# A change to a kernel

A Trainium2 kernel in Tile. Each change is traced through the code before it is run; then its result is given, and at the end why.

## The inputs

From the reference program:

~~~python
D_MODEL = 1024
BATCH = 1
SEQ = 2048
DEPTH = 1
DEC_BATCH = 1
DEC_SEQ = 256
PAST_LEN = 128
HEAD_DIM = 64
M_HEADS = 8
M_WIDTH = M_HEADS * HEAD_DIM
A_HEADS = 8
A_KV_HEADS = 2
A_WIDTH = A_HEADS * HEAD_DIM
KV_WIDTH = A_KV_HEADS * HEAD_DIM
MIX_WIDTH = M_WIDTH + A_WIDTH
N_GATES = 4 * M_HEADS
IN_COLS = 4 * M_WIDTH + N_GATES + A_WIDTH + 2 * KV_WIDTH
D_FF = 2816
CONV_W = 3
GRID_W = 64
CHUNK = 64
Q_BLOCK = 128
ROPE_THETA = 10000.0
EPS = 1e-6
kernel_name = "hybrid_mlstm_gqa_convffn_encoder"
_drawn_inputs = setup_inputs
def setup_inputs(seed: int = 0) -> dict:
    key = jax.random.key(seed)
    ks = jax.random.split(key, 20)
    nrm = jax.random.normal
    f32 = jnp.float32
    forget_bias = jnp.tile(jnp.linspace(3.0, 6.0, M_HEADS, dtype=f32), 2)
    b_gates = jnp.concatenate([
        0.1 * nrm(ks[0], (DEPTH, 2 * M_HEADS), f32),
        forget_bias[None] + 0.1 * nrm(ks[1], (DEPTH, 2 * M_HEADS), f32),
    ], axis=-1)
    conv_center = jnp.array([0.0, 1.0, 0.0], f32).reshape(1, 3, 1)
    return {
        "x_prompt": nrm(ks[2], (BATCH, SEQ, D_MODEL), f32),
        "x_sample": nrm(ks[3], (DEC_BATCH, DEC_SEQ, D_MODEL), f32),
        "w_in": nrm(ks[4], (DEPTH, D_MODEL, IN_COLS), f32) * D_MODEL ** -0.5,
        "b_gates": b_gates,
        "mh_norm_w": 1.0 + 0.05 * nrm(ks[5], (DEPTH, M_WIDTH), f32),
        "q_norm_w": 1.0 + 0.05 * nrm(ks[6], (DEPTH, HEAD_DIM), f32),
        "k_norm_w": 1.0 + 0.05 * nrm(ks[7], (DEPTH, HEAD_DIM), f32),
        "w_out": nrm(ks[8], (DEPTH, MIX_WIDTH, D_MODEL), f32) * MIX_WIDTH ** -0.5,
        "norm1_w": 1.0 + 0.05 * nrm(ks[9], (DEPTH, D_MODEL), f32),
        "norm2_w": 1.0 + 0.05 * nrm(ks[10], (DEPTH, D_MODEL), f32),
        "w_up": nrm(ks[11], (DEPTH, D_MODEL, 2 * D_FF), f32) * D_MODEL ** -0.5,
        "conv_w": conv_center + 0.3 * nrm(ks[12], (DEPTH, CONV_W, 2 * D_FF), f32),
        "conv_b": 0.01 * nrm(ks[13], (DEPTH, 2 * D_FF), f32),
        "w_down": nrm(ks[14], (DEPTH, D_FF, D_MODEL), f32) * D_FF ** -0.5,
        "final_norm_w": 1.0 + 0.05 * nrm(ks[15], (D_MODEL,), f32),
    }
def setup_inputs(seed=0):
    import zlib
    import numpy as np
    out = dict(_drawn_inputs(seed))
    spreads = {}
    factors = {'q_norm_w': 8.0, 'k_norm_w': 8.0, 'conv_b': 7.639, 'mh_norm_w': 3.215}
    for name, (base, spread) in spreads.items():
        noise = np.random.default_rng([zlib.crc32(name.encode()), seed]).standard_normal(out[name].shape)
        drawn = base * np.exp(spread * noise) if base else spread * noise
        out[name] = __import__('jax').numpy.asarray(drawn.astype(out[name].dtype))
    for name, factor in factors.items():
        out[name] = (out[name] * factor).astype(out[name].dtype)
    return out
~~~

## The kernel

This version passes the check below. Parts that the changes do not touch are left out, as marked.

~~~python
from contextlib import ExitStack
import numpy as np
import concourse.bass as bass
import concourse.tile as tile
from concourse import mybir
from concourse.masks import make_identity
F32 = mybir.dt.float32
F32R = mybir.dt.float32r
AF = mybir.ActivationFunctionType
ALU = mybir.AluOpType
AX = mybir.AxisListType
PSUM = bass.MemoryType.PSUM
DRAM = bass.MemoryType.DRAM
P = 128
D = 1024
NCC = D // P
T1, T2 = 2048, 256
T = T1 + T2
NT = T // P
NT1 = T1 // P
HD = 64
FF = 2816
NFC = FF // P
EPS = 1e-6
NEG = -1e30
ACOL = 2048
MPRI = 2000
STORE = "sync"
SCB = 4
MB = 2
MJ = 1
BLK = 768
BT = 256
NB = T // BT
NTB = 8
CX = 8
WU = 5
NX0 = 2
NPC = 1
WSTEP = 2
MXE = 4
LASTP = 3
OW3 = 3
OTB = 3
MXB = 8
LAGO = 2
AB = 3
NH = 386
NW = 2 * NH + 1
DT = (0, 2 * NH, 2 * NH + BLK, T)
APRI = 1000
WB = 8
RST = 512
QZB = 2
RWM = 4
S1B = 2
DMB = 3
KWB = 2
CSTEP = 1
# ... lines 60 to 66 stand in the diff
PB = 4
PEB = 3
XB = 6
PLAG = 2
ZT = 3
SG = 3
RS = 2
TP = 4
V, G = "vector", "gpsimd"
P0 = ((V, G),) * 4
P1 = ((V, G),) * 7
# ... lines 78 to 83 stand in the diff
    pass
def rstd_of(g, pool, ms, n, name):
    nc = g.nc
    r = pool.tile([P, n], F32, tag="rstd", name=name)
    nc.gpsimd.tensor_scalar(r, ms, EPS, None, ALU.add)
    nc.gpsimd.tensor_tensor(r, r, g.mhalf[:, 0:n], ALU.pow)
    return r
def split(g, hi, lo, src, r, col=None):
    nc = g.nc
    nc.sync.dma_start(r, src)
    nc.scalar.activation(hi, r, AF.Copy, scale=1.0 if col is None else col)
    if col is None:
        nc.vector.tensor_tensor(lo, r, f32(hi), ALU.subtract)
    else:
        nc.vector.scalar_tensor_tensor(lo, r, col, f32(hi), ALU.mult, ALU.subtract)
def load_split(g, hi, lo, src, pool, name, step, col=None, bufs=2):
    n = src.shape[-1]
    for k in range(0, n, step):
        r = pool.tile([P, step], F32, tag="raw", name=f"{name}_{k}", bufs=bufs)
        split(g, hi[:, k:k + step], lo[:, k:k + step], src[:, k:k + step], r, col)
def rstd_bc(g, sp, pp, sqs, n, ptag, name, bufs=1):
    nc = g.nc
    k = n // P
    ps = pp.tile([P, 512], F32, tag=ptag, name="rs_" + name, bufs=bufs)
    for t in range(k):
        for i, sq in enumerate(sqs):
            nc.tensor.matmul(ps[:, 504 + 2 * t:506 + 2 * t], sq[:, t * P:(t + 1) * P], g.ones, start=i == 0,
                             stop=i == len(sqs) - 1)
    r = sp.tile([P, 4], F32, tag="rcol", name="rcol_" + name)[:, 0:k]
    nc.vector.tensor_scalar(r, ps[:, 504:504 + 2 * k].rearrange("p (t o) -> p t o", o=2)[:, :, 0], EPS, None, ALU.add)
    nc.gpsimd.tensor_tensor(r, r, g.mhalf[:, 0:k], ALU.pow)
    for t in range(k):
        nc.tensor.matmul(ps[:, t * P:(t + 1) * P], r[:, t:t + 1].to_broadcast([P, P]), g.ident, start=True, stop=True)
    return ps[:, 0:n]
def phase_a(g, tc, sw, st_x, after_x, after_mm, after_pj):
    nc = g.nc
    with ExitStack() as st:
        sp = st.enter_context(tc.tile_pool(name="a_s", bufs=2, reuse_waits="tile"))
        cp = st.enter_context(tc.tile_pool(name="a_c", bufs=1, reuse_waits="tile"))
        pp = st.enter_context(tc.tile_pool(name="a_p", bufs=2, space=PSUM, reuse_waits="tile"))
        st_f = st.enter_context(ExitStack())
        wp = st_f.enter_context(tc.tile_pool(name="a_w", bufs=1, reuse_waits="tile"))
        sf = st_f.enter_context(tc.tile_pool(name="a_f", bufs=2, reuse_waits="tile"))
        st_j = st.enter_context(ExitStack())
        pj_ = st_j.enter_context(tc.tile_pool(name="a_j", bufs=2, space=PSUM, reuse_waits="tile"))
        sx = st_x.enter_context(tc.tile_pool(name="a_x", bufs=2, side="right", reuse_waits="tile"))
        pp.tile([P, 2, P], F32R, tag="pk", name="place_pk")
        qkw = cp.tile([P, 2, HD], F32, name="qkw")
        rot = cp.tile([P, 2, HD], F32, name="rot")
        tab = cp.tile([P, NT1, 2, 2, HD], F32, name="tab")
        bgb = cp.tile([P, 32], F32, name="bgb")
        gps = [cp.tile([P, 2, 64], F32, name=f"gp{k}") for k in range(3)]
        ws = [wp.tile([P, 2, 800], F32R, name=f"w_a{c}") for c in range(NCC)]
        nTs = {}
        order = list(range(NT1, NT)) + list(range(NT1))
        first = [sw.tile([P, D], F32, tag="w", name=f"first{k}", bufs=WB) for k in range(8)]
        xw = [first[k].rearrange("p (c t) -> p c t", c=NCC) for k in range(NX0)]
        def front(i):
            b, c0 = i // 2, (i % 2) * P
            nT = nTs[i] = sf.tile([P, NCC, 2, P], F32R, tag="nT", name=f"n1T{i}", bufs=3)
            n = order.index(i)
            x = xw[n] if n < NX0 else sx.tile([P, NCC, P], F32, tag="x", name=f"x{i}", bufs=3)
            nc.sync.dma_start(x, g.xT[b, :, :, c0:c0 + P])
            xq = sx.tile([P, NCC, P], F32, tag="xq", name=f"xq{i}", bufs=2)
            nc.scalar.activation(xq, x, AF.Square, scale=1.0 / 32.0)
            sq = sf.tile([P, P], F32, tag="sq", name=f"sq{i}")
            if n == 0:
                nc.vector.tensor_reduce(sq, xq.rearrange("p c t -> p t c"), AX.X, ALU.add)
            else:
                for k in (4, 2):
                    nc.gpsimd.tensor_tensor(xq[:, 0:k], xq[:, 0:k], xq[:, k:2 * k], ALU.add)
                nc.gpsimd.tensor_tensor(sq, xq[:, 0], xq[:, 1], ALU.add)
            r = rstd_bc(g, sf, pp if n else pj_, [sq], P, "rs" if n else "pj", f"a{i}", bufs=2)
            nc.vector.tensor_tensor(x, x, r.unsqueeze(1).to_broadcast([P, NCC, P]), ALU.mult)
            nc.scalar.activation(nT[:, :, 0, :], x, AF.Copy)
            nc.vector.tensor_tensor(nT[:, :, 1, :], x, f32(nT[:, :, 0, :]), ALU.subtract)
            g.st.dma_start(g.n1_d[b, :, :, :, c0:c0 + P], f32(nT))
        def weights(cs):
            for c in cs:
                r = first[NX0 + c] if NX0 + c < 8 else sx.tile([P, D], F32, tag="x", name=f"ra{c}", bufs=3)
                split(g, ws[c][:, 0, :], ws[c][:, 1, :], g.w_a[c], r[:, 0:800], g.n1w[:, c:c + 1])
        def tables():
            nc.sync.dma_start(bgb, g.b_gates.to_broadcast([P, 32]))
            for n in (slice(0, 4), slice(4, NT1)):
# ... lines 168 to 177 left out
            for t in (qkw, rot):
                nc.vector.tensor_scalar(t[:, 0, :], t[:, 0, :], 0.125, None, ALU.mult)
        def tables2(n):
            eng = nc.vector if n.start < TDVE else nc.gpsimd
            for a in (1, 0):
                for r, t in enumerate((qkw, rot)):
                    eng.tensor_tensor(tab[:, n, a, r, :], tab[:, n, 0, r, :],
                                            t[:, a:a + 1, :].to_broadcast([P, n.stop - n.start, HD]), ALU.mult)
        def mm(*tiles):
            pjs = [pj_.tile([P, 1024], F32, tag="pj", name=f"pj{i}", bufs=2) for i in tiles]
            cols = ((0, 512), (512, 800))
            if tiles[0] == order[0]:
                steps = [(t, z, c) for c in range(NCC) for t in range(len(tiles)) for z in cols]
            else:
                steps = [(0, z, c) for z in cols for c in range(NCC)]
            for t, (c0, c1), c in steps:
                for k, (a, b) in enumerate(((0, 0), (0, 1), (1, 0))):
                    nc.tensor.matmul(pjs[t][:, c0:c1], nTs[tiles[t]][:, c, a, :], ws[c][:, b, c0:c1],
                                     start=(c == 0 and k == 0), stop=(c == NCC - 1 and k == 2))
            for i in tiles:
                nTs.pop(i)
            return pjs
        def post1(i, pj):
            qk = sp.tile([P, 10, HD], F32, tag="qk", name=f"qk{i}")
            nc.scalar.activation(qk, pj[:, 0:640].rearrange("p (h d) -> p h d", d=HD), AF.Copy)
            v = sp.tile([P, 2, 2, HD], F32R, tag="v", name=f"v{i}", bufs=2)
            pv = pj[:, 640:768].rearrange("p (h d) -> p h d", d=HD)
            nc.scalar.activation(v[:, :, 0], pv, AF.Copy)
            nc.vector.tensor_tensor(v[:, :, 1], pv, f32(v[:, :, 0]), ALU.subtract)
            nc.scalar.dma_start(g.v_d[:, :, i].rearrange("g p a d -> p g a d"), f32(v))
            gt = g.gtm[:, i]
            nc.vector.tensor_tensor(gt, pj[:, 768:800].rearrange("p (a k) -> p a k", a=2),
                                    bgb.rearrange("p (a k) -> p a k", a=2), ALU.add)
            xh = sp.tile([P, 10, HD], F32, tag="xh", name=f"xh{i}", bufs=1)
            nc.scalar.activation(xh, qk, AF.Square, scale=0.125)
# ... lines 213 to 217 left out
            t1 = sp.tile([P, 10, HD], F32, tag="t1", name=f"t1_{i}")
            t2 = sp.tile([P, 10, HD], F32, tag="t2", name=f"t2_{i}", bufs=1)
# ... lines 220 to 238 left out
        def gates(i0, n):
            f = g.gtm[:, i0:i0 + n, 1, :]
            t4 = sp.tile([P, 4, 4, 16], F32, tag="t4", name=f"t4_{i0}", bufs=1)
# ... lines 242 to 298 left out
def gate_math(g, tc):
# ... lines 300 to 302 left out
    for (c0, c1) in SEGS:
# ... lines 304 to 307 left out
    with ExitStack() as st:
        sp = st.enter_context(tc.tile_pool(name="g_s", bufs=1, side="right", reuse_waits="tile"))
        pp = st.enter_context(tc.tile_pool(name="g_p", bufs=1, space=PSUM, side="right", reuse_waits="tile"))
# ... lines 311 to 319 left out
        end = (select("e_last", [[0, P]], -(P - 1), 1), select("e_first", [[0, P]], 0, -1))
# ... lines 321 to 338 left out
        nm = sp.tile([P, 2, NT, 8], F32, name="nm")
        nc.vector.tensor_tensor(nm, b.rearrange("p n b h -> p b n h"), mt, ALU.subtract)
        pe = []
        for d in range(2):
            pe.append(pp.tile([P, 2, NT, 8], F32, tag="pb" if d else "pt", name=f"pe{d}"))
# ... lines 344 to 348 left out
        for d in range(2):
            nc.vector.tensor_copy(nml[:, d], pe[d][:, 1])
            for (c0, c1) in SEGS:
                dst, src = (slice(c0 + 1, c1), slice(c0, c1 - 1))[::1 - 2 * d]
# ... lines 353 to 359 left out
        nc.scalar.activation(tok(3), mt, AF.Exp, scale=-1.0)
# ... lines 361 to 378 left out
def attention(g, tc, s1, s2, pp):
    nc = g.nc
    sp = s1
# ... lines 382 to 388 left out
    def load_kv(grp, k0, k1, after=None):
# ... lines 390 to 392 left out
        sp = s2 if n == NT1 else s1
# ... lines 394 to 439 left out
        s.nm = "%d_%d" % s.qs[0][0:2]
# ... lines 441 to 452 left out
    def maxstep(s):
        t, z0 = s.todo.pop(0)
        w = min(512, s.nk * P - z0 * 512)
        ps = pp.tile([P, 512], F32, tag="sc", name=f"px{s.nm}_{t}_{z0}")
# ... lines 457 to 469 left out
    def scores(s, kp):
# ... lines 471 to 473 left out
        for z in range(2):
            ps = pp.tile([P, 512], F32, tag="sc", name=f"ps{s.nm}_{kp}_{z}")
# ... lines 476 to 551 left out
def mlstm(g, tc, s1, sp, sw, sn, pj_, pm):
# ... lines 553 to 559 left out
    def weights(p):
# ... lines 561 to 568 left out
        for i in range(NT):
            s.C.append(sp.tile([P, 2, 65], F32, tag="C", name=f"C{p}_{i}", bufs=NT))
        for b in range(NB):
            s.kT.append(s1.tile([P, BT], F32, tag="kT", name=f"mkT{p}_{b}", bufs=NB))
            s.qb.append(s1.tile([P, 2, 2, P], F32, tag="qb", name=f"qb{p}_{b}", bufs=NB))
            s.va.append(s1.tile([P, 2, 2, 65], F32, tag="va", name=f"va{p}_{b}", bufs=NB))
# ... lines 575 to 581 left out
        nm = f"{s.p}_{b}"
# ... lines 583 to 605 left out
        nm = f"{s.p}_{b}"
# ... lines 607 to 636 left out
        nm = f"{s.p}_{b}"
# ... lines 638 to 648 left out
    def upd(s, i):
        nm = f"{s.p}_{i}"
        kw = s.kw.pop(i)
        pu = pm.tile([P, 2, 130], F32, tag="m", name="mu" + nm)
        lo, hi = SEGS[0] if i < NT1 else SEGS[1]
# ... lines 654 to 662 left out
        for (c0, c1) in SEGS:
# ... lines 664 to 669 left out
    def out_a(s, i):
        nm = f"{s.p}_{i}"
# ... lines 672 to 675 left out
        for d in range(2):
# ... lines 677 to 679 left out
            for h in range(2):
                nc.scalar.activation(o.dm[:, d, h], o.dm[:, d, h], AF.Exp,
                                     bias=tm[:, i, 0, d, 2 * s.p + h:2 * s.p + h + 1])
# ... lines 683 to 688 left out
    def out_b(s, i, o):
        nm = f"{s.p}_{i}"
# ... lines 691 to 701 left out
        o.s1 = sp.tile([P, 2, 2, 65], F32, tag="s1", name="s1" + nm, bufs=S1B)
        nc.vector.tensor_tensor(o.s1, pI.rearrange("p h d e -> p d h e"),
                                tm[:, i, 2, :, s.hs].unsqueeze(3).to_broadcast([P, 2, 2, 65]), ALU.mult)
    def out_c(s, i, o):
        nm = f"{s.p}_{i}"
        s1 = o.s1
# ... lines 708 to 727 left out
    def out_d(s, i, o):
        nm = f"{s.p}_{i}"
# ... lines 730 to 732 left out
        if s.p < LASTP:
            nc.scalar.activation(mx, pT, AF.Copy, scale=mhw[:, s.p:s.p + 1])
        else:
            nc.vector.tensor_tensor(mx, pT, s.og[i // 2][:, (i % 2) * P:(i % 2) * P + P], ALU.mult)
# ... lines 737 to 752 left out
    def out_steps(s):
        os_ = {}
        s.og = {}
        for i in range(NT + DLAG):
            if s.p == LASTP and i % 2 == 0 and i < NT:
                proj_qo(s, i // 2)
            if DLAG <= i:
                with tc.high_priority(offset=MPRI):
                    out_d(s, i - DLAG, os_.pop(i - DLAG))
# ... lines 762 to 772 left out
    for p in range(4):
        with tc.high_priority(offset=MPRI):
            recur(s)
        outs = out_steps(s)
        if p < 3:
            s2 = weights(p + 1)
            ps = proj_steps(s2)
            for _ in range(4):
                yield next(outs)
            while True:
                a, b = next(outs, None), next(ps, None)
                if a is None and b is None:
# ... lines 785 to 787 left out
        else:
            yield from outs
def phase_c(g, sn, sp, pp, wps):
# ... lines 791 to 793 left out
    def weights(c):
        wo.append([wps[c // 4].tile([P, 2, 512], F32R, tag="w", name=f"wo{c}_{k}", bufs=WB) for k in range(2)])
        for k, w in enumerate(wo[c]):
            t = sp.tile([P, 512], F32, tag="x", name=f"ro{c}_{k}", bufs=CX)
            split(g, w[:, 0, :], w[:, 1, :], g.w_out[0, c * P:c * P + P, 512 * k:512 * k + 512], t)
    def loads(b):
        mx = []
        x = [sp.tile([P, 2, BT], F32, tag="x", name=f"cx{b}_{z}", bufs=CX) for z in range(4)]
        for z in range(4):
            for o in range(2):
                c = 2 * z + o
                if b % 2:
                    m = sp.tile([P, 2, BT], F32R, tag="mx", name=f"cmx{b}_{c}", bufs=MXB)
                else:
                    m = sn.tile([P, 2, BT], F32R, tag="nT", name=f"cmx{b}_{c}", bufs=NTB)
                nc.sync.dma_start(f32(m[:, 1]), g.mix_d[b, :, c])
                nc.scalar.activation(m[:, 0], f32(m[:, 1]), AF.Copy)
                nc.vector.tensor_tensor(m[:, 1], f32(m[:, 1]), f32(m[:, 0]), ALU.subtract)
                mx.append(m)
# ... lines 813 to 815 left out
    def mm(b, z, mx):
        po = pp.tile([P, 2, BT], F32, tag="po", name=f"po{b}_{z}")
        for o in range(2):
            n = slice(((2 * z + o) % 4) * P, ((2 * z + o) % 4 + 1) * P)
            for c in range(NCC):
                for k, (a, h) in enumerate(((0, 0), (0, 1), (1, 0))):
                    nc.tensor.matmul(po[:, o], wo[c][z // 2][:, a, n], mx[c][:, h, :],
                                     start=(c == 0 and k == 0), stop=(c == NCC - 1 and k == 2))
        return po
    def post(b, z, x, po, acc):
        nc.vector.tensor_tensor(x[z], po, x[z], ALU.add)
        g.st.dma_start(g.x1_d[b, :, 2 * z:2 * z + 2], x[z])
        q = acc if z == 0 else sp.tile([P, 2, BT], F32, tag="sq", name=f"csq{b}_{z}", bufs=1)
        nc.scalar.activation(q, x[z], AF.Square, scale=1.0 / 32.0)
        if z:
            nc.gpsimd.tensor_tensor(acc, acc, q, ALU.add)
    def tail(b, x, acc):
        nc.gpsimd.tensor_tensor(acc[:, 0], acc[:, 0], acc[:, 1], ALU.add)
        r = rstd_bc(g, sp, pp, [acc[:, 0]], BT, "r", f"c{b}")
        for z in range(4):
            for o in range(2):
                nc.vector.scalar_tensor_tensor(x[z][:, o], x[z][:, o], g.n2w[:, 2 * z + o:2 * z + o + 1],
                                               r, ALU.mult, ALU.mult)
            g.st.dma_start(g.n2_d[:, 2 * z:2 * z + 2, b * BT:(b + 1) * BT], x[z])
        g.normed.add(b)
    for c in range(NCC):
        weights(c)
        if c % WSTEP == WSTEP - 1:
            yield None
    prev = None
    for b in range(NB):
        yield 2 * b
        x, mx = loads(b)
        for z in range(4):
            po = mm(b, z, mx)
            if z == 0:
                if prev is not None:
                    tail(*prev)
                acc = sp.tile([P, 2, BT], F32, tag="acc", name=f"cacc{b}", bufs=1)
            post(b, z, x, po, acc)
            if z < 3:
                yield None
        prev = (b, x, acc)
    g.c_end = lambda: tail(*prev)
OPS = ("11", "21", "t2", "t1", "t3", "22", "t4")
EARLY, LATE = OPS[:3], OPS[3:]
def n2_ops(pool, b, which):
    return {k: pool.tile([P, NCC // 2, 2, NH], F32R, tag="n" + k, name=f"n{k}_{b}", bufs=1) for k in which}
def n2_load(g, ops, b, k, engs=("vector", "vector")):
    nc = g.nc
    n = (DT[b + 1] - DT[b]) // 2
    if k[0] == "t":
        i, h = SUMS[k]
        src = g.n2t_d[b, i, :, :, h]
    else:
        t = DT[b] + n * (int(k[1]) - 1)
        src = g.n2_d[:, NCC // 2 * (int(k[0]) - 1):, t:t + n]
    for z in range(0, NCC // 2, 2):
        hi, lo = (ops[k][:, z:z + 2, a, 0:n] for a in range(2))
        nc.sync.dma_start(f32(lo), src[:, z:z + 2, 0:n])
        nc.scalar.activation(hi, f32(lo), AF.Copy)
        getattr(nc, engs[z // 2]).tensor_tensor(lo, f32(lo), f32(hi), ALU.subtract)
SUMS = {"t1": (0, 0), "t3": (0, 1), "t4": (1, 0), "t2": (1, 1)}
def n2_sums(g, pool, b, c, engs=("gpsimd",) * 4):
    nc = g.nc
    n = (DT[b + 1] - DT[b]) // 2
    rs = []
    for k in range(2):
        r = pool.tile([P, D], F32, tag="raw", name=f"rn{b}_{c}_{k}", bufs=RW)[:, 0:2 * n].rearrange("p (h t) -> p h t", h=2)
        nc.sync.dma_start(r, g.n2_d[:, c + NCC // 2 * k, DT[b]:DT[b + 1]].rearrange("p (h t) -> p h t", h=2))
        rs.append(r)
    (b11, b12), (b21, b22) = ((r[:, 0], r[:, 1]) for r in rs)
    for eng, (o, p, q) in zip(engs, ((b11, b12, b11), (b12, b22, b12), (b22, b22, b11), (b21, b21, b22))):
# ... lines 889 to 922 stand in the diff
            nc.scalar.activation(o, p, AF.Copy)
        def add(o, p, q):
# ... lines 925 to 1098 stand in the diff
    g.nc = nc
    g.st = getattr(nc, STORE)
    g.__dict__.update(aps)
    with ExitStack() as st:
        dp = st.enter_context(tc.tile_pool(name="dram", bufs=1, space=DRAM))
        kp = st.enter_context(tc.tile_pool(name="konst", bufs=1))
        def pool(stack, name, **kw):
            return stack.enter_context(tc.tile_pool(name=name, reuse_waits="tile", **kw))
        def dram(name, shape):
            setattr(g, name, dp.tile(shape, F32, name=name))
        dram("n1_d", [NB, P, NCC, 2, BT])
        dram("n2_d", [P, NCC, T])
# ... lines 1111 to 1116 stand in the diff
        dram("nm_d", [NT, 16, P])
        dram("og_d", [4, NB, P, 2, P])
        g.ident = kp.tile([P, P], F32, name="ident")
        make_identity(nc, g.ident)
        g.identr = kp.tile([P, P], F32R, name="identr")
        nc.vector.tensor_copy(g.identr, g.ident)
        g.mhalf = kp.tile([P, 16], F32, name="mhalf")
        nc.gpsimd.memset(g.mhalf, -0.5)
        g.ones = kp.tile([P, 2], F32, name="ones")
        nc.gpsimd.memset(g.ones, 1.0)
        nw = kp.tile([P, 3, NCC], F32, name="nw")
        nc.sync.dma_start(nw, g.norms)
        g.n1w, g.n2w, g.fw = (nw[:, k] for k in range(3))
        s_wo = st.enter_context(ExitStack())
        with ExitStack() as s2:
            ab = pool(s2, "ab", bufs=1)
            g.tm = ab.tile([P, NT, 4, 2, 8], F32, name="tm")
            g.dec = ab.tile([P, 4, 2, NT], F32, name="dec")
            sw = pool(s_wo, "m_w", bufs=1, side="right")
            g.raw = pool(s_wo, "m_r", bufs=2, side="right")
            s_m = s2.enter_context(ExitStack())
            with ExitStack() as s3:
                rp = pool(s3, "rowp", bufs=1)
                g.rows = rp.tile([40, 2, T], F32, name="rows")
                g.gtm = rp.tile([P, NT, 2, 16], F32, name="gtm")
                def after_x():
                    g.sn = pool(s_wo, "m_n", bufs=1, side="right")
                def after_mm():
                    g.sm = pool(s_m, "m_s", bufs=2, side="right")
                def after_pj():
                    g.pj = pool(s_m, "m_j", bufs=MJ, space=PSUM, side="right")
                phase_a(g, tc, sw, s3.enter_context(ExitStack()), after_x, after_mm, after_pj)
                gate_math(g, tc)
            sm2 = pool(s_m, "m_o", bufs=2, side="right")
            pm = pool(s_m, "m_p", bufs=MB, space=PSUM, side="right")
            sk = pool(s2, "b_k", bufs=1)
            sa = pool(s2, "b_s", bufs=2)
            pa = pool(s2, "b_p", bufs=SCB, space=PSUM)
            def after_m():
# ... lines 1156 to 1158 left out
                pc = pool(s_wo, "c_p", bufs=2, space=PSUM, side="right")
                return phase_c(g, g.sn, sc, pc, (sw, swo))
            rest = run_both(g, tc, attention(g, tc, sa, sk, pa), mlstm(g, tc, g.sm, sm2, sw, g.sn, g.pj, pm), after_m)
        with ExitStack() as s2:
            s1 = pool(s2, "d_1", bufs=2)
            pd = pool(s2, "d_u", bufs=2, space=PSUM)
            ops = n2_ops(s1, 0, EARLY)
            todo = [lambda c=c: n2_sums(g, s1, 0, c) for c in range(NCC // 2)]
            todo[TP:TP] = [lambda k=k: n2_load(g, ops, 0, k) for k in EARLY[:2]]
            todo += [lambda: n2_load(g, ops, 0, EARLY[2])]
            for _ in rest:
                if todo and g.normed >= {t // BT for t in range(DT[1])}:
# ... lines 1171 to 1175 left out
            first = [up_start(g, s1, pd, ops, 0, NFC)]
            g.c_end()
            s_wo.close()
            phase_d(g, tc, s1, pd, ops, first)
        for n in list(aps):
            if n.startswith("dbg_"):
                nc.sync.dma_start(aps[n], getattr(g, n[4:])[:])
def run_both(g, tc, a, m, after_m):
    na = 32 * (8 * 2.2 + 1) + 4 * 3.2
    nm = (NT * 6 + 1) + 2 * (NT * 8.7 + 4) + (NT * 5.7 + 4) + NT * OW3
# ... lines 1186 to 1188 left out
    while da is not None or dm is not None:
        if dm is not None and (da is None or dm * na < LEAD * da * nm):
            s = next(m, None)
            dm = None if s is None else dm + s
            if dm is None:
                c = after_m()
                tile_c = next(c)
        else:
            for _ in range(CSTEP):
                if c is not None and (tile_c is None or tile_c in g.mixed):
                    tile_c = next(c, NT)
            if c is not None and APRI:
# ... lines 1201 to 1204 left out
            da = None if s is None else da + s
    return c
def rope_table():
    row = np.repeat(np.arange(T1 // 64, dtype=np.float32), 64)
    col = np.tile(np.arange(64, dtype=np.float32), T1 // 64)
# ... lines 1210 to 1214 left out
_OUTS = [("yT", (NCC, P, T))]
def layout(inputs):
    x = np.concatenate([inputs["x_prompt"][0], inputs["x_sample"][0]], axis=0)
    w_in = inputs["w_in"][0]
    def col(v):
        return v.reshape(-1, P).T
    w_m = w_in[:, :ACOL].reshape(NCC, P, 4, 4, P).transpose(3, 0, 1, 2, 4)
    w_m = np.concatenate([w_m[:LASTP], w_m[LASTP:][:, :, :, [1, 2, 0, 3]]], axis=0)
    arrays = {
        "xT": x.reshape(NB, BT, NCC, P).transpose(0, 3, 2, 1),
        "w_a": np.concatenate([w_in[:, ACOL + 32:ACOL + 800], w_in[:, ACOL:ACOL + 32]], axis=1).reshape(NCC, P, 800),
        "w_m": w_m.reshape(4, NCC, P, 512),
        "w_up": inputs["w_up"][0].reshape(NCC, P, 2 * NFC, P).transpose(2, 1, 0, 3),
        "conv": np.stack([col(inputs["conv_w"][0, k]) for k in range(3)] + [col(inputs["conv_b"][0])], axis=1),
# ... lines 1229 to 1232 left out
    for n in ("b_gates", "q_norm_w", "k_norm_w", "w_out", "w_down"):
# ... lines 1234 to 1250 left out
~~~

## The check

Each version is built for the chip and then run in the instruction-level simulator with its race detector on. The run must end, and the outputs must be finite and agree with the reference within bounds. A version can fail by a data race, a semaphore race, a deadlock, NaN or inf, wrong values, a read of memory that it has not written, or a refusal by the build. The simulator fills memory that was never written with NaN and refuses most reads of bytes that still belong to an earlier tile. Tile gives a tile its slot at its first write; tiles of one tag take their slots in the order in which the code first writes them, while other ready work may be reordered; a deadlock over slots is found when the kernel is built. The race detector takes semaphore waits and drains, with what follows from them, as order. Queue order serves between TensorE's matmuls and transposes, except in the row-tile case below; on another engine it does not order a compute instruction's write after an earlier compute instruction's read, whatever the distance. It also counts as data races, when nothing orders them, two engines on one PSUM bank and 32-partition quadrant, reads included; two matmuls from different row tiles of one tiling mode into one bank and quadrant; and two Pool instructions in which different Q7 cores both read or both write the same 16 partitions, the cores being counted from each operand's start partition. A wait on an engine's compute instruction covers its earlier compute instructions. Most reads of SBUF or PSUM bytes last written under another tensor's name are refused, padding included.

## Change 1, to the kernel above

~~~diff
--- before.py
+++ after.py
@@ -60,7 +60,7 @@
 TDVE = 6
 LEAD = 1.3
 WD = 4
-YB = 3
+YB = 4
 UB = 3
 RW = 4
 PO = 4
@@ -78,6 +78,13 @@
 LOP = ()
 DLAG = 6
 SEGS = ((0, NT1), (NT1, NT))
+ND = T // BLK
+NG = NFC // 2
+TMB = 3
+ACB = 1
+SQB = 2
+WSD = ("t2", "t3", "t1", "22")
+DOPS = ("11", "21", "22", "t1", "t2", "t3", "t4")
 def f32(ap):
     return ap.bitcast(F32)
 class Ctx:
@@ -889,34 +896,54 @@
         getattr(nc, eng).tensor_tensor(o, p, q, ALU.subtract)
     for k in range(2):
         g.st.dma_start(g.n2t_d[b, k, :, c, :, 0:n], rs[k])
+def w_sums(g, s1, a11, a12, a21, a22, dst, nm):
+    nc = g.nc
+    t1, t2, t4 = (s1.tile([P, D // 2], F32, tag="tmp", name=f"tw{k}_{nm}", bufs=TMB) for k in (1, 2, 4))
+    for k, o, p, q, op in ((2, t1, a21, a22, ALU.add), (0, t2, t1, a11, ALU.subtract),
+                           (1, a21, a11, a21, ALU.subtract), (3, t4, a12, t2, ALU.subtract)):
+        nc.gpsimd.tensor_tensor(o, p, q, op)
+        g.st.dma_start(dst[:, k], o)
+    return {"t1": t1, "t2": t2, "t3": a21, "22": t4}
+def split_w(g, s1, src, nm):
+    nc = g.nc
+    w = s1.tile([P, 2, NCC // 2, P], F32R, tag="wu", name="wu" + nm, bufs=WU)
+    hi, lo = (w[:, a].rearrange("p c n -> p (c n)") for a in range(2))
+    nc.scalar.activation(hi, src, AF.Copy)
+    nc.vector.tensor_tensor(lo, src, f32(hi), ALU.subtract)
+    return w
 def up_start(g, s1, ps, ops, b, jj):
     nc = g.nc
     n = (DT[b + 1] - DT[b]) // 2
     nm = f"{b}_{jj}"
-    r1, r2 = (s1.tile([P, D], F32, tag="raw", name=f"ru{b}_{jj + k}", bufs=RW) for k in range(2))
+    h = D // 2
+    def raw(k):
+        return s1.tile([P, D], F32, tag="raw", name=f"ru{k}_{nm}", bufs=RW)
+    r1, r2 = raw(1), raw(2)
     nc.sync.dma_start(r1, g.w_up[jj].rearrange("p c n -> p (c n)"))
-    nc.sync.dma_start(r2, g.w_up[jj + 1].rearrange("p c n -> p (c n)"))
-    h = D // 2
-    a11, a12, a21, a22 = r1[:, 0:h], r1[:, h:D], r2[:, 0:h], r2[:, h:D]
-    t1, t2, t4 = (s1.tile([P, h], F32, tag="tmp", name=f"tw{k}_{nm}", bufs=3) for k in (1, 2, 4))
+    wsrc = {"11": r1[:, 0:h], "21": r1[:, h:D], "t4": r2[:, h:D]}
+    dst = g.wsu_d[jj // 2]
+    if b:
+        r3, r4 = raw(3), s1.tile([P, h], F32, tag="tmp", name=f"ru4_{nm}", bufs=TMB)
+        nc.sync.dma_start(r3, dst[:, 0:2].rearrange("p k n -> p (k n)"))
+        nc.sync.dma_start(r2[:, 0:h], dst[:, 2])
+        nc.sync.dma_start(r4, dst[:, 3])
+        nc.sync.dma_start(r2[:, h:D], g.w_up[jj + 1, :, NCC // 2:NCC].rearrange("p c n -> p (c n)"))
+        wsrc.update({"t2": r3[:, 0:h], "t3": r3[:, h:D], "t1": r2[:, 0:h], "22": r4})
+    else:
+        nc.sync.dma_start(r2, g.w_up[jj + 1].rearrange("p c n -> p (c n)"))
     def bank(k):
         return ps.tile([P, 512], F32, tag="p", name=f"p{k}_{nm}", bufs=PB)[:, 0:n]
-    def mul(p, k, src, add=False):
-        w = s1.tile([P, 2, NCC // 2, P], F32R, tag="wu", name=f"wu{k}_{nm}", bufs=WU)
-        hi, lo = (w[:, a].rearrange("p c n -> p (c n)") for a in range(2))
-        nc.scalar.activation(hi, src, AF.Copy)
-        nc.vector.tensor_tensor(lo, src, f32(hi), ALU.subtract)
+    def mul(p, k, add=False):
+        w = split_w(g, s1, wsrc[k], f"{k}_{nm}")
         for c in range(NCC // 2):
             for i, (aa, bb) in enumerate(((0, 0), (0, 1), (1, 0))):
                 nc.tensor.matmul(p, w[:, aa, c, :], ops[k][:, c, bb, 0:n], start=c == 0 and i == 0 and not add,
                                  stop=c == NCC // 2 - 1 and i == 2, skip_group_check=add)
     p1, p2 = bank("a"), bank("b")
-    mul(p1, "11", a11)
-    mul(p2, "21", a12)
-    nc.gpsimd.tensor_tensor(t1, a21, a22, ALU.add)
-    nc.gpsimd.tensor_tensor(t2, t1, a11, ALU.subtract)
-    nc.gpsimd.tensor_tensor(a21, a11, a21, ALU.subtract)
-    nc.gpsimd.tensor_tensor(t4, a12, t2, ALU.subtract)
+    mul(p1, "11")
+    mul(p2, "21")
+    if not b:
+        wsrc.update(w_sums(g, s1, r1[:, 0:h], r1[:, h:D], r2[:, 0:h], r2[:, h:D], dst, nm))
     def rest(u1, u2):
         u11, u12, u21, u22 = u1[:, 0:n], u1[:, n:2 * n], u2[:, 0:n], u2[:, n:2 * n]
         def copy(o, p):
@@ -925,174 +952,201 @@
             nc.vector.tensor_tensor(o, p, q, ALU.add)
         copy(u11, p1)
         add(u11, p2, u11)
-        mul(p1, "t2", t2, True)
+        mul(p1, "t2", True)
         copy(u12, p1)
         p3 = bank("c")
-        mul(p3, "t1", t1)
+        mul(p3, "t1")
         copy(u21, p3)
-        mul(p1, "t3", a21, True)
+        mul(p1, "t3", True)
         copy(u22, p1)
         add(u22, u22, u21)
-        mul(p3, "22", t4, True)
+        mul(p3, "22", True)
         add(u12, p3, u12)
-        mul(p1, "t4", a22, True)
+        mul(p1, "t4", True)
         copy(u21, p1)
     return rest
+def n2_block(g, s1, sl, b):
+    ops = {}
+    for k, e in zip(OPS, P1):
+        ops.update(n2_ops(s1 if k in EARLY else sl, b, [k]))
+        n2_load(g, ops, b, k, engs=e)
+    return ops
 def phase_d(g, tc, s1, pd, ops, first):
     nc = g.nc
-    ND = T // BLK
+    with ExitStack() as st:
+        sl = st.enter_context(tc.tile_pool(name="d_l", bufs=1, reuse_waits="tile"))
+        pp = st.enter_context(tc.tile_pool(name="d_p", bufs=2, space=PSUM, reuse_waits="tile"))
+        with ExitStack() as su:
+            up_phase(g, tc, su, s1, sl, (pd, pp), ops, first)
+        down_phase(g, tc, st, s1, sl, (pp, pd))
+def up_phase(g, tc, st, s1, sl, banks, ops, first):
+    nc = g.nc
+    sa = st.enter_context(tc.tile_pool(name="d_a", bufs=1, reuse_waits="tile"))
+    sp = st.enter_context(tc.tile_pool(name="d_s", bufs=2, reuse_waits="tile"))
+    late = n2_ops(sl, 0, LATE)
+    for k, e in zip(LATE, P0):
+        n2_load(g, late, 0, k, engs=e)
+    ops.update(late)
+    cw = sa.tile([P, 4, 2 * NFC], F32, name="cw")
+    nc.sync.dma_start(cw, g.conv)
+    NC = NW - BLK
+    carry = sa.tile([P, 2 * NFC, NC], F32, name="carry")
+    turn = [0]
+    H = BLK // 2
+    def up(b, j):
+        rest = first.pop() if first else up_start(g, s1, banks[turn[0] % 2], ops, b, j)
+        turn[0] += 1
+        us = [sp.tile([P, NW], F32, tag="u", name=f"u{b}_{j + k}", bufs=UB) for k in range(2)]
+        o = NC if b else 1
+        nn = DT[b + 1] - DT[b]
+        rest(*(u[:, o:o + nn] for u in us))
+        return us
+    def conv(b, jj, u, y):
+        if b:
+            nc.scalar.activation(u[:, 0:NC], carry[:, jj, :], AF.Copy)
+        if b < ND - 1:
+            nc.scalar.activation(carry[:, jj, :], u[:, BLK:NW], AF.Copy)
+        nc.scalar.activation(y, u[:, 1:1 + BLK], AF.Identity, scale=cw[:, 1, jj:jj + 1], bias=cw[:, 3, jj:jj + 1])
+        cut = T1 - b * BLK
+        if cut < BLK:
+            yc = sp.tile([P, 2], F32, tag="yc", name=f"yc{b}_{jj}", bufs=2)
+            nc.scalar.activation(yc, y[:, cut - 1:cut + 1], AF.Copy)
+        for k, (s, e) in ((0, (0 if b else 1, BLK)), (2, (0, BLK if b < ND - 1 else BLK - 1))):
+            nc.vector.scalar_tensor_tensor(y[:, s:e], u[:, s + k:e + k], cw[:, k, jj:jj + 1], y[:, s:e],
+                                           ALU.mult, ALU.add)
+        if cut < BLK:
+            for t, k in ((cut - 1, 0), (cut, 2)):
+                nc.scalar.activation(y[:, t:t + 1], u[:, t + k:t + k + 1], AF.Identity,
+                                     scale=cw[:, k, jj:jj + 1], bias=yc[:, t - cut + 1:t - cut + 2])
+    def act_ops(b, gi, ya):
+        for k, src in (("11", ya[:, 0, 0]), ("21", ya[:, 1, 0]), ("22", ya[:, 1, 1])):
+            g.st.dma_start(g.act_d[b, DOPS.index(k), :, gi], src)
+        ts = sa.tile([P, 4, H], F32, tag="ts", name=f"ts{b}_{gi}", bufs=1)
+        (b11, b12), (b21, b22) = ((ya[:, k, z] for z in range(2)) for k in range(2))
+        t1, t2, t3, t4 = (ts[:, k] for k in range(4))
+        for o, p, q in ((t1, b12, b11), (t2, b22, t1), (t3, b22, b12), (t4, b21, t2)):
+            nc.gpsimd.tensor_tensor(o, p, q, ALU.subtract)
+        g.st.dma_start(g.act_d[b, 3:7, :, gi].rearrange("k p n -> p k n"), ts)
+    for b in range(ND):
+        if b:
+            ops = n2_block(g, s1, sl, b)
+        for gi in range(NG):
+            j = 2 * gi
+            if b < ND - 1 and SG <= gi < SG + NCC // 2:
+                n2_sums(g, s1, b + 1, gi - SG)
+            if b == 1:
+                r = [s1.tile([P, D], F32, tag="raw", name=f"rd{gi}_{k}", bufs=RW) for k in range(2)]
+                for k in range(2):
+                    nc.sync.dma_start(r[k], g.w_down[0, (j + k) * P:(j + k + 1) * P, :])
+                h = D // 2
+                w_sums(g, s1, r[0][:, 0:h], r[1][:, 0:h], r[0][:, h:D], r[1][:, h:D],
+                       g.wsd_d[:, :, gi].rearrange("k p n -> p k n"), f"d{gi}")
+            yg = sa.tile([P, 2, 2, H], F32, tag="y", name=f"yg{b}_{j}", bufs=YB)
+            ya = sa.tile([P, 2, 2, H], F32, tag="y", name=f"ya{b}_{j}", bufs=YB)
+            for y, jj in ((yg, j + NFC), (ya, j)):
+                us = up(b, jj)
+                for k in range(2):
+                    yk = y[:, k].rearrange("p z n -> p (z n)")
+                    conv(b, jj + k, us[k], yk)
+                    if y is yg:
+                        nc.scalar.activation(yk, yk, AF.Silu)
+                    else:
+                        nc.vector.tensor_tensor(yk, yk, yg[:, k].rearrange("p z n -> p (z n)"), ALU.mult)
+            act_ops(b, gi, ya)
+def down_phase(g, tc, st, s1, sl, banks):
+    nc = g.nc
+    sp = st.enter_context(tc.tile_pool(name="e_s", bufs=2, reuse_waits="tile"))
     KB = BLK // BT
-    groups = [list(range(j, j + 2)) for j in range(0, NFC, 2)]
-    with ExitStack() as st:
-        sa = st.enter_context(tc.tile_pool(name="d_a", bufs=1, reuse_waits="tile"))
-        sl = st.enter_context(tc.tile_pool(name="d_l", bufs=1, reuse_waits="tile"))
-        sp = st.enter_context(tc.tile_pool(name="d_s", bufs=2, reuse_waits="tile"))
-        pp = st.enter_context(tc.tile_pool(name="d_p", bufs=2, space=PSUM, reuse_waits="tile"))
-        def acc_tiles(b):
-            return [sa.tile([P, KB, BT], F32, tag=f"acc{c}", name=f"acc{b}_{c}", bufs=1) for c in range(NCC)]
-        acc0 = acc_tiles(0)
-        late = n2_ops(sl, 0, LATE)
-        for k, e in zip(LATE, P0):
-            n2_load(g, late, 0, k, engs=e)
-        ops.update(late)
-        cp = st.enter_context(tc.tile_pool(name="d_c", bufs=1, reuse_waits="tile"))
-        cw = cp.tile([P, 4, 2 * NFC], F32, name="cw")
-        nc.sync.dma_start(cw, g.conv)
-        NC = NW - BLK
-        carry = cp.tile([P, 2 * NFC, NC], F32, name="carry")
-        for b in range(ND):
-            nn = DT[b + 1] - DT[b]
-            if b:
-                ops = n2_ops(s1, b, EARLY)
-                ops.update(n2_ops(sl, b, LATE))
-                for k, e in zip(OPS, P1):
-                    n2_load(g, ops, b, k, engs=e)
-            accs = []
-            for c, a in enumerate(acc_tiles(b) if b else acc0):
-                nc.sync.dma_start(a, g.x1_d[KB * b:KB * b + KB, :, c].rearrange("k p t -> p k t"))
-                accs.append(a.rearrange("p k t -> p (k t)"))
-            def up(j):
-                rest = first.pop() if first else up_start(g, s1, pd, ops, b, j)
-                us = [sp.tile([P, NW], F32, tag="u", name=f"u{b}_{j + k}", bufs=UB) for k in range(2)]
-                o = NC if b else 1
-                rest(*(u[:, o:o + nn] for u in us))
-                return [conv(j + k, u) for k, u in enumerate(us)]
-            def conv(jj, u):
-                if b:
-                    nc.scalar.activation(u[:, 0:NC], carry[:, jj, :], AF.Copy)
-                if b < ND - 1:
-                    nc.scalar.activation(carry[:, jj, :], u[:, BLK:NW], AF.Copy)
-                y = sa.tile([P, BLK], F32, tag="y", name=f"y{b}_{jj}", bufs=YB)
-                nc.scalar.activation(y, u[:, 1:1 + BLK], AF.Identity, scale=cw[:, 1, jj:jj + 1], bias=cw[:, 3, jj:jj + 1])
-                cut = T1 - b * BLK
-                if cut < BLK:
-                    yc = sp.tile([P, 2], F32, tag="yc", name=f"yc{b}_{jj}", bufs=2)
-                    nc.scalar.activation(yc, y[:, cut - 1:cut + 1], AF.Copy)
-                for k, (s, e) in ((0, (0 if b else 1, BLK)), (2, (0, BLK if b < ND - 1 else BLK - 1))):
-                    nc.vector.scalar_tensor_tensor(y[:, s:e], u[:, s + k:e + k], cw[:, k, jj:jj + 1], y[:, s:e],
-                                                   ALU.mult, ALU.add)
-                if cut < BLK:
-                    for t, k in ((cut - 1, 0), (cut, 2)):
-                        nc.scalar.activation(y[:, t:t + 1], u[:, t + k:t + k + 1], AF.Identity,
-                                             scale=cw[:, k, jj:jj + 1], bias=yc[:, t - cut + 1:t - cut + 2])
-                return y
-            def finish(z0, z1):
-                end = b == ND - 1
-                if not end:
-                    sq = sa.tile([P, 4, BLK // 2], F32, tag="act", name=f"dsq{b}_{z0}", bufs=AB)
-                sm = sp.tile([P, BLK // 2], F32, tag="sm", name=f"sm{b}_{z0}", bufs=1)[:, 0:z1 - z0]
-                sms = [sm]
-                for c in range(NCC):
-                    a = accs[c][:, z0:z1]
-                    if c == 0:
-                        q = sm
-                    elif end:
-                        q = sa.tile([P, BLK], F32, tag="y", name=f"dsq{b}_{z0}_{c}", bufs=YB)[:, 0:z1 - z0]
-                    else:
-                        q = sq[:, c % 4, 0:z1 - z0]
-                    nc.scalar.activation(q, a, AF.Square, scale=1.0 / 32.0)
-                    if c < NCC - RS or not end:
-                        if c:
-                            nc.gpsimd.tensor_tensor(sm, sm, q, ALU.add)
-                    else:
-                        sms.append(q)
-                    nc.scalar.activation(a, a, AF.Copy, scale=g.fw[:, c:c + 1])
-                r = rstd_bc(g, sp, pd if end else pp, sms, z1 - z0, "p" if end else "po", f"d{b}_{z0}", bufs=PB if end else PO)
-                def out(c):
-                    a = accs[c][:, z0:z1]
-                    nc.vector.tensor_tensor(a, a, r, ALU.mult)
-                    g.st.dma_start(g.yT[c, :, b * BLK + z0:b * BLK + z1], a)
-                return [lambda c=c: out(c) for c in range(NCC)]
-            def down(nm, acts, wds, order, fin=False):
-                for (c, z0, z1) in order:
-                    po = pp.tile([P, 512], F32, tag="po", name=f"pd{b}_{nm}_{c}_{z0}", bufs=PO)[:, 0:z1 - z0]
-                    for j in range(len(acts)):
-                        for k, (aa, bb) in enumerate(((0, 0), (0, 1), (1, 0))):
-                            nc.tensor.matmul(po, wds[j][c // 4][:, aa, c % 4 * P:(c % 4 + 1) * P], acts[j][:, bb, z0:z1],
-                                             start=(j == 0 and k == 0), stop=(j == len(acts) - 1 and k == 2))
-                    nc.vector.tensor_tensor(accs[c][:, z0:z1], po, accs[c][:, z0:z1], ALU.add)
-                    end = b == ND - 1 and z1 == BLK
-                    if outs and c >= LAGO and not end:
-                        outs.pop(0)()
-                    if fin and c == NCC - 1:
-                        if end:
-                            outs.extend(finish(z0, z1))
-                        else:
-                            while outs:
-                                outs.pop(0)()
-                            outs.extend(finish(z0, z1))
-                        if b < ND - 1 or z1 == BLK:
-                            while outs:
-                                outs.pop(0)()
-            def cols(n, cmajor=False):
-                zs = [(BLK * z // n, BLK * (z + 1) // n) for z in range(n)]
-                return [(c, *z) for c in range(NCC) for z in zs] if cmajor else [(c, *z) for z in zs for c in range(NCC)]
-            outs = []
-            pend = None
-            for gi, gr in enumerate(groups):
-                acts, wds = [], []
-                last = gi == len(groups) - 1 and b == ND - 1
-                if b < ND - 1 and SG <= gi < SG + NCC // 2:
-                    n2_sums(g, s1, b + 1, gi - SG)
-                ygs = up(gr[0] + NFC)
-                for y in ygs:
-                    nc.scalar.activation(y, y, AF.Silu)
-                yas = up(gr[0])
-                def spare(k):
-                    return n2_ops(s1, ND, [k])[k].rearrange("p c a n -> p (c a n)")
-                for k, j in enumerate(gr):
-                    nc.vector.tensor_tensor(yas[k], yas[k], ygs[k], ALU.mult)
-                    if last and k:
-                        act = spare(EARLY[2])[:, 0:2 * BLK].rearrange("p (a t) -> p a t", a=2)
-                    else:
-                        act = sa.tile([P, 2, BLK], F32R, tag="act", name=f"act{b}_{j}", bufs=AB)
-                    nc.scalar.activation(act[:, 0, :], yas[k], AF.Copy)
-                    nc.vector.tensor_tensor(act[:, 1, :], yas[k], f32(act[:, 0, :]), ALU.subtract)
-                    acts.append(act)
-                    r = s1.tile([P, D], F32, tag="raw", name=f"rd{b}_{j}", bufs=RW)
-                    nc.sync.dma_start(r, g.w_down[0, j * P:(j + 1) * P, :])
-                    if last:
-                        w = spare(EARLY[k])[:, 0:2 * D].rearrange("p (z a n) -> p z a n", z=2, a=2)
-                    wd = []
-                    for z in range(2):
-                        wd.append(w[:, z] if last else sp.tile([P, 2, D // 2], F32R, tag="wd", name=f"wd{b}_{j}_{z}", bufs=WD))
-                        nc.scalar.activation(wd[z][:, 0], r[:, z * 512:(z + 1) * 512], AF.Copy)
-                        nc.vector.tensor_tensor(wd[z][:, 1], r[:, z * 512:(z + 1) * 512], f32(wd[z][:, 0]), ALU.subtract)
-                    wds.append(wd)
-                if last:
-                    o = cols(3)
-                    down(gi - 1, pend[0], pend[1], o[0:ZT * NCC])
-                    for z in range(ZT):
-                        down(gi, acts, wds, o[z * NCC:(z + 1) * NCC], True)
-                    if ZT < 3:
-                        down(gi, pend[0] + acts, pend[1] + wds, o[ZT * NCC:], True)
-                    pend = None
-                else:
-                    if pend is not None:
-                        down(gi - 1, *pend, cols(2, True))
-                    pend = (acts, wds)
-            if pend is not None:
-                down(gi, *pend, cols(2), True)
+    H = BLK // 2
+    hd = D // 2
+    Z = (slice(0, H), slice(H, BLK))
+    turn = [0]
+    def act_tile(b, k, g0, g1):
+        key = OPS[turn[0] % len(OPS)]
+        t = n2_ops(s1 if key in EARLY else sl, ND + turn[0], [key])[key]
+        turn[0] += 1
+        src = g.act_d[b, DOPS.index(k)]
+        for z in range(0, g1 - g0, 2):
+            m = min(2, g1 - g0 - z)
+            hi, lo = (t[:, z:z + m, a, 0:H] for a in range(2))
+            nc.sync.dma_start(f32(lo), src[:, g0 + z:g0 + z + m])
+            nc.scalar.activation(hi, f32(lo), AF.Copy)
+            nc.vector.tensor_tensor(lo, f32(lo), f32(hi), ALU.subtract)
+        return t
+    def wts(b, k, g0, g1):
+        r = s1.tile([P, 2, hd], F32, tag="raw", name=f"re{b}_{k}_{g0}", bufs=RW)[:, 0:g1 - g0]
+        if k in WSD:
+            nc.sync.dma_start(r, g.wsd_d[WSD.index(k), :, g0:g1])
+        else:
+            c0, j0 = {"11": (0, 0), "21": (0, 1), "t4": (hd, 1)}[k]
+            src = g.w_down[0].rearrange("(q two p) n -> two p q n", two=2, p=P)
+            nc.sync.dma_start(r, src[j0, :, g0:g1, c0:c0 + hd])
+        return [split_w(g, s1, r[:, i], f"e{b}_{k}_{g0 + i}") for i in range(g1 - g0)]
+    def square(accs, b, c, z, sms, end):
+        a = accs[c][:, Z[z]]
+        first = not sms
+        q = sp.tile([P, H], F32, tag=f"sm{z}" if first else "sq", name=f"sq{b}_{c}_{z}", bufs=1 if first else SQB)
+        nc.scalar.activation(q, a, AF.Square, scale=1.0 / 32.0)
+        if first or end:
+            sms.append(q)
+        else:
+            nc.gpsimd.tensor_tensor(sms[0], sms[0], q, ALU.add)
+        nc.scalar.activation(a, a, AF.Copy, scale=g.fw[:, c:c + 1])
+    def finish(accs, b, z, sms, bank):
+        r = rstd_bc(g, sp, bank, sms, H, "p", f"d{b}_{z}", bufs=4)
+        def out(c):
+            a = accs[c][:, Z[z]]
+            nc.vector.tensor_tensor(a, a, r, ALU.mult)
+            g.st.dma_start(g.yT[c, :, b * BLK + z * H:b * BLK + (z + 1) * H], a)
+        for c in range(NCC):
+            out(c)
+    HALF = NCC // 2
+    for b in range(ND):
+        accs = []
+        for c in range(NCC):
+            a = sp.tile([P, KB, BT], F32, tag=f"acc{c}", name=f"acc{b}_{c}", bufs=ACB)
+            nc.sync.dma_start(a, g.x1_d[KB * b:KB * b + KB, :, c].rearrange("k p t -> p k t"))
+            accs.append(a.rearrange("p k t -> p (k t)"))
+        one, two = banks[b % 2], banks[1 - b % 2]
+        sms = ([], [])
+        def newbanks(pool, nm):
+            return [pool.tile([P, 512], F32, tag="p", name=f"p{nm}{b}_{c}", bufs=4)[:, 0:H] for c in range(HALF)]
+        def add(ps, c0, z, fin):
+            for c in range(HALF):
+                a = accs[c0 + c][:, Z[z]]
+                nc.vector.tensor_tensor(a, ps[c], a, ALU.add)
+                if fin:
+                    square(accs, b, c0 + c, z, sms[z], b == ND - 1 and c0 == HALF and z == 0)
+        def mul(ps, k, more):
+            for g0, g1 in ((0, 4), (4, 8), (8, NG)):
+                t = act_tile(b, k, g0, g1)
+                for z in range(g0, g1, 2):
+                    for i, w in enumerate(wts(b, k, z, min(z + 2, g1))):
+                        gi = z + i
+                        for c in range(HALF):
+                            for m, (aa, bb) in enumerate(((0, 0), (0, 1), (1, 0))):
+                                nc.tensor.matmul(ps[c], w[:, aa, c, :], t[:, gi - g0, bb, 0:H],
+                                                 start=gi == 0 and m == 0 and not more,
+                                                 stop=gi == NG - 1 and m == 2, skip_group_check=more)
+        p1 = newbanks(one, "f")
+        mul(p1, "11", False)
+        add(p1, 0, 0, False)
+        p2 = newbanks(two, "g")
+        mul(p2, "21", False)
+        add(p2, 0, 0, True)
+        mul(p1, "t2", True)
+        add(p1, 0, 1, False)
+        p3 = newbanks(two, "h")
+        mul(p3, "t1", False)
+        add(p3, HALF, 1, False)
+        mul(p1, "t3", True)
+        add(p1, HALF, 1, True)
+        mul(p3, "22", True)
+        add(p3, 0, 1, True)
+        finish(accs, b, 1, sms[1], two)
+        mul(p1, "t4", True)
+        add(p1, HALF, 0, True)
+        finish(accs, b, 0, sms[0], one)
 def body(tc, aps, phases="abcd"):
     nc = tc.nc
     g = Ctx()
@@ -1111,6 +1165,9 @@
         dram("n2t_d", [len(DT) - 1, 2, P, NCC // 2, 2, NH])
         dram("mix_d", [NB, P, NCC, BT])
         dram("x1_d", [NB, P, NCC, BT])
+        dram("wsu_d", [NFC, P, 4, D // 2])
+        dram("wsd_d", [4, P, NG, D // 2])
+        dram("act_d", [ND, 7, P, NG, BLK // 2])
         dram("q_d", [8, NT, P, P])
         dram("k_d", [2, P, T])
         dram("v_d", [2, P, NT, 2, HD])
~~~

### Trace

Step 1. The hunks in order.
- Constants: `YB` goes from 3 to 4. `ND`=3, `NG`=11, `TMB`=3, `SQB`=2, `ACB`=1, `WSD` and `DOPS` are new.
- `w_sums` forms and stores weight sums (tag `tmp`). `split_w` fills tag `wu`.
- `up_start` stores the sums in `g.wsu_d[jj // 2]` at b=0 and loads them at b=1,2 (tags `raw`, `tmp`).
- `phase_d` becomes `up_phase` and `down_phase`. Pools `d_a` and `d_s` close before `e_s` opens. PSUM tag `p` is used in both `pd` and `pp`, four buffers each.
- `up_phase`: tiles `y` are now [P,2,2,384], `ts` is [P,4,384], and activations go to `g.act_d`. At b=1 the down weight sums go to `g.wsd_d`.
- `down_phase`: act tiles reuse tags `n11`..`nt4`. Tags `acc{c}`, `sm0`, `sm1` and `sq` live in `e_s`.
- `body`: three DRAM tensors are added.

Step 2. Space. The old phase held acc 8 x 3 KiB, y 9, act 18 and wd 16 KiB beside the other tags. The up half now holds y 4 x 6 = 24 KiB and ts 6 KiB, without acc, act and wd. The down half holds acc 24 KiB plus five 1.5 KiB squares. Both are below the old total. PSUM takes 4 banks in `pd` and 4 in `pp`, the 8 banks of the chip.

Step 3. Are the weight sums stored under the index that is later read? `w_sums` writes t1 at 2, t2 at 0, a11-a21 at 1 and t4 at 3. At b=1, `dst[:, 0:2]` gives r3 = (t2, t3), `dst[:, 2]` gives t1 and `dst[:, 3]` gives "22". `wsrc.update` maps them so. jj reaches 42, index 21 of 22. All of `wsu_d` is written at b=0, since j takes 0..20 and 22..42 in twos. The order between store and load is a dependency that Tile tracks.

Step 4. In `w_sums`, is a21 overwritten too early? t1 = a21+a22 is issued on Pool first, then t2 = t1-a11, then a21 = a11-a21, elementwise in place with equal partitions. The early product "11" reads r1 left, which is not overwritten. "21" reads r1 right, also intact. "t4" reads r2 right, intact. The values keep the old formulas.

Step 5. Slots in the up half. At b=1 `up_start` takes three `raw` and one `tmp`; `n2_sums` and the down sums take two `raw` each, and their last readers are stores or earlier products. No user needs more than four `raw` at once, and none waits for a later one. Tag `tmp` has three slots and `w_sums` asks for exactly three. `wu` (5) is consumed one product at a time. `y` needs two tiles per gi out of four. `up` alternates banks: turn 0 pops the `first` made in `pd`, turn 1 uses `pp`. Each call needs three of four banks.

Step 6. Activations. `act_ops` writes DOPS indices 0, 1, 2 with ya[0,0], ya[1,0], ya[1,1], then 3:7 with t1..t4: b12-b11, b22-t1, b22-b12, b21-t2. All 7 x 11 blocks of each b are written. `act_tile` at g0=8, g1=11 loads m=2 then m=1, and the products read gi-g0 of 0..2, so every element read was written in that tile. Tag width NH=386 covers H=384.

Step 7. Down weights. "11" reads even j, columns 0:512; "21" reads odd j, columns 0:512; "t4" reads odd j, columns 512:1024. `w_sums` at b=1 got a11 = r0 left, a12 = r1 left, a21 = r0 right, a22 = r1 right, in agreement. `wsd_d` is complete for gi 0..10. `wts` takes one `raw` of [P,2,512] and two `wu` per call; five `wu` slots suffice.

Step 8. PSUM in the down half. p1 keeps four banks of `one` from "11" to the last add. p2 takes the four of `two`; after `add(p2, 0, 0, True)` they are free for p3. `start` is set at gi=0, m=0 only for a first product, so with `more` set the bits stay set and the matmuls accumulate. Each c has its own bank, so one group's start cannot clear another's bits, as the Trainium skill's PSUM page describes the zero region. Intermediate reads by Vector are tracked by Tile. `finish(accs, b, 1, sms[1], two)` takes a bank that p3 released; the last `finish` takes one of `one` after p1 is read. This holds.

Step 9. The squares. `q = sp.tile([P, H], F32, tag=f"sm{z}" if first else "sq", ..., bufs=1 if first else SQB)`.
- b=0, z=0: c=0 becomes `sm0` and is put in `sms`. For c=1..3 and 4..7, q is in `sq`, and `nc.gpsimd.tensor_tensor(sms[0], sms[0], q, ALU.add)` is its last reader. Two slots rotate freely.
- b=1 is the same. For z=1, `end` is always False.
- b=2, z=0: `add(p2, 0, 0, True)` has c0=0, so end is False. `add(p1, HALF, 0, True)` passes `b == ND - 1 and c0 == HALF and z == 0`, which is True for all four c.

Step 10. How many `sq` tiles stay live there? For c=4,5,6,7 the branch `if first or end: sms.append(q)` runs with no Pool add, so four tiles wait for `finish`. `sms[0]` becomes [sm0, q4, q5, q6, q7]. The tag has SQB = 2 slots. q4 and q5 take both. The write of q6, `nc.scalar.activation(q, a, AF.Square, ...)`, needs q4's slot.

Step 11. Who releases q4? Its only readers are in `rstd_bc`: `for t in range(k)` outside `for i, sq in enumerate(sqs)`, with k=3. PE order is t=0: sm0, q4, q5, q6, q7; then t=1 and t=2 over the same list. The last read of q4 is at t=2, behind the t=0 matmul on q6. That matmul needs q6 written, q6 needs q4's slot, and q4's release needs the t=2 matmul. The cycle is closed. Even with matmuls reordered, could q4's three reads come first? Each reads q4 alone, but the t=0 matmul on q6 closes its accumulation group before t=1 writes the same PSUM bank, and the writes to one tile keep their order. The removed code retained only `RS`=2 such tiles (`c < NCC - RS`), in tag `y` with three slots; here the limit by RS is gone.

Step 12. The remaining places. `accs` with ACB=1 is reloaded at b+1 after the stores of `out`, with no cycle. Pools close in stack order, since `su` ends before `e_s` opens. Pool adds have SBUF operands only. Operand types of `split_w` match the old `mul`. No build refusal shows before scheduling.

Step 13. Forecast. A deadlock over slots is expected when the kernel is built, before any value is compared.

Verdict before the run: it deadlocks (chance of passing: 4 in 100).

### Result

The version deadlocked.

~~~text
DeadlockException: Deadlock detected!
Tile sq2_6_0_37835 (needed by I-37836, InstActivation from kernel.py::1089) is waiting for a slot of tag 'sq' of pool 'e_s' (bufs=2); all of that tag's slots are held by sq2_4_0_37827, sq2_5_0_37831.
If the tiles on a line above must be live at the same time, raise bufs= for their tag or give some of them another tag.
  line 1303, in kernel: with tile.TileContext(nc, schedule_with_timeline_sim=True) as tc:
~~~

## Trying a fix

Steps 10 and 11 already found this. The waiting `sq2_6_0` is block 2, c=6, z=0, and the holders `sq2_4_0` and `sq2_5_0` are q4 and q5 in the two slots of tag `sq` in `e_s`. Four slots for q4 to q7 are the supply.

~~~diff
--- before.py
+++ after.py
@@ -83,5 +83,5 @@
 TMB = 3
 ACB = 1
-SQB = 2
+SQB = 4
 WSD = ("t2", "t3", "t1", "22")
 DOPS = ("11", "21", "22", "t1", "t2", "t3", "t4")
~~~

With four slots, c=4..7 of block 2 can all be written before `rstd_bc` reads them, and the earlier squares are released by their Pool adds. The cost is two tiles of 1.5 KiB: `e_s` comes to about 33 KiB, below the roughly 41 KiB that `d_a` and `d_s` held and gave back. The remaining risk is a fault in the down half that the build never reached, such as wrong values or a race; the recounted products and block indices agree. Chance of passing: 88 in 100.

The patched version gave wrong values.

~~~text
output 0 (1, 2048, 1024): relative error 4.750e-01 (under 2e-2 is asked for); farthest at (0, 1841, 1017): -1.6903560161590576 for 1.4033482074737549
output 1 (1, 256, 1024): relative error 5.522e-01 (under 2e-2 is asked for); farthest at (0, 99, 78): -0.808900773525238 for 1.9900591373443604
~~~

### A second try, on top of the first

The first fault is gone: the build and the run now end, and wrong values that it hid show in both outputs. In `act_ops` the line `(b11, b12), (b21, b22) = ((ya[:, k, z] for z in range(2)) for k in range(2))` nests lazy generators. Python takes both items from the outer one, and finds it exhausted, before it unpacks the inner ones; by then `k` is 1 for both. So b11 and b12 name `ya[:, 1, 0]` and `ya[:, 1, 1]`, and t1 becomes b22-b21, t2 b21, t3 and t4 zero. Products "11" and "21" stay right; every quarter using a t operand is wrong, including (0, 1841, 1017) and (0, 99, 78). Step 6 missed this. The repair must bind each pair while its own `k` holds; `n2_sums` already builds plain pairs.

~~~diff
--- before.py
+++ after.py
@@ -1023,5 +1023,5 @@
             g.st.dma_start(g.act_d[b, DOPS.index(k), :, gi], src)
         ts = sa.tile([P, 4, H], F32, tag="ts", name=f"ts{b}_{gi}", bufs=1)
-        (b11, b12), (b21, b22) = ((ya[:, k, z] for z in range(2)) for k in range(2))
+        (b11, b12), (b21, b22) = ((ya[:, k, 0], ya[:, k, 1]) for k in range(2))
         t1, t2, t3, t4 = (ts[:, k] for k in range(4))
         for o, p, q in ((t1, b12, b11), (t2, b22, t1), (t3, b22, b12), (t4, b21, t2)):
~~~

The tuple evaluates `k` as the outer generator yields it, so b11 and b12 come from chunk 0 and the four differences match the formulas of `n2_sums`. The seven products then sum to the four quarters. The error pattern fits: output 1 lies wholly in second halves, where both channel halves were wrong, and is worse than output 0. No tile, slot or instruction count changes; only another wrong operand hidden behind this one could still fail the comparison. Chance of passing: 95 in 100.

The patched version passed the check.

The check confirms both repairs together: the slots last and both outputs lie within the bounds; the patched version was not run on a chip. Each cures its fault, with two more 1.5 KiB slots as the only cost and no overlap given up. No other printed unpacking nests generators and reads the outer variable late. The first try says "the recounted products and block indices agree"; the operands of the t products did not.

## Why change 1 failed

Tile releases a slot only when every access to its tile is done, so tiles that a consumer reads all in turn and then all again, in an order that is kept, need a slot each. Before the change `c < NCC - RS` kept two such squares, in a tag of three slots.

A second fault lay behind the deadlock. Python runs a generator's body when it is unpacked, and looks up an enclosing loop variable at that moment. The removed code formed no differences of activations, and `n2_sums` takes its pairs from a list, as tuples built at once.

On a chip. The build stops while the instructions are being ordered, so no program exists and nothing reaches a chip.

The trace in hindsight. The forecast of a deadlock was right, and steps 10 and 11 decided it. "One fault stands" in step 13 is false: with the slots raised, the first try gave wrong values. Step 6 is false in "b12-b11, b22-t1, b22-b12, b21-t2": it read the names in the subtractions and did not check what the unpacking bound to them.

Step 2 is false in "five 1.5 KiB squares": `sm0`, `sm1` and two `sq` slots make four. Step 5 is false in "their last readers are stores or earlier products": `r[1]` of the down sums is neither stored nor used by a product, and its last reader is the Pool subtraction that forms t4. Step 7 is false in "two `wu` per call": the call for g0 = 10, g1 = 11 takes one. Step 11 is false in "the t=0 matmul on q6 closes its accumulation group": `stop` falls on q7, index 4 of 0 to 4. The cycle stands regardless.

The index maps of steps 3, 6 and 7 are borne out by the patched version, which keeps them; only the operands behind the stored differences were wrong.

To carry over. When a reduction keeps its partial tiles in a list instead of folding each one, count the tiles retained at once, in whichever block keeps the most, against `bufs` of their tag. Check also whether the consumer's loop reads the first tile again after the last one. When a formula looks right, trace each name back to the line that binds it; nested generators bind late. A deadlock at build time says nothing about the values behind it.
